# A change to a kernel

A Trainium2 kernel in raw Bass. Each change is traced through the code before it is run; then its result is given, and at the end why.

## The inputs

From the reference program:

~~~python
D_MODEL = 1024
BATCH = 1
SEQ = 512
DEPTH = 2
GRID_W = 64
CTX_LEN = 256
MLA_HEADS = 8
MLA_NOPE = 64
MLA_ROPE = 32
MLA_V = 64
MLA_QK = MLA_NOPE + MLA_ROPE
MLA_WIDTH = MLA_HEADS * MLA_V
Q_RANK = 256
KV_RANK = 128
SC_WIDTH = 256
SC_K = 3
CF_WIDTH = 256
CF_K = 31
D_MIX = MLA_WIDTH + SC_WIDTH + CF_WIDTH
IN_SPLITS = (Q_RANK, KV_RANK, MLA_ROPE, MLA_WIDTH, SC_WIDTH, SC_WIDTH, SC_WIDTH, SC_WIDTH, 2 * CF_WIDTH, CF_WIDTH)
D_IN = Q_RANK + KV_RANK + MLA_ROPE + MLA_WIDTH + 4 * SC_WIDTH + 3 * CF_WIDTH
ROPE_THETA = 10000.0
Q_BLOCK = 128
EPS = 1e-6
LN_EPS = 1e-5
DEPTH_2 = 1
HEAD_DIM = 64
N_HEADS_DIL = 8
N_HEADS_FOX = 8
D_DIL = N_HEADS_DIL * HEAD_DIM
D_FOX = N_HEADS_FOX * HEAD_DIM
D_MIX_2 = D_DIL + D_FOX
D_IN_2 = 3 * D_DIL + 3 * D_FOX + N_HEADS_FOX
DILATED_BRANCHES = ((128, 1), (512, 4), (2048, 16))
SEG = 128
BLOCK_Q = 128
N_BUCKETS = 32
MAX_DISTANCE = 2048
N_GROUPS = 4
EXPERTS_PER_GROUP = 8
N_EXPERTS = N_GROUPS * EXPERTS_PER_GROUP
D_EXPERT = 256
def setup_inputs(seed=0):
    out = dict(first_inputs(seed))
    for name, value in second_inputs(seed + 1).items():
        if name != "x":
            out[name + "_2"] = value
    return out
def setup_inputs(seed=0):
    import zlib
    import numpy as np
    out = dict(_drawn_inputs(seed))
    spreads = {}
    factors = {'q_norm_w': 8.0,
     'kv_norm_w': 5.466,
     'q_head_norm_w': 8.0,
     'k_head_norm_w': 8.0,
     'cf_conv_b': 3.1,
     'cf_ln_w': 4.962,
     'cf_ln_b': 4.354,
     'cf_pw_b': 3.43,
     'out_norm_dil_2': 4.054,
     'out_norm_fox_2': 3.52,
     'ffn_norm_2': 3.076,
     'b_router_group_2': 8.0,
     'b_router_expert_2': 8.0,
     'final_norm_2': 2.739}
    for name, (base, spread) in spreads.items():
        noise = np.random.default_rng([zlib.crc32(name.encode()), seed]).standard_normal(out[name].shape)
        drawn = base * np.exp(spread * noise) if base else spread * noise
        out[name] = __import__('jax').numpy.asarray(drawn.astype(out[name].dtype))
    for name, factor in factors.items():
        out[name] = (out[name] * factor).astype(out[name].dtype)
    return out
~~~

## The kernel

This version passes the check below. Parts that the changes do not touch are left out, as marked.

~~~python
from contextlib import ExitStack
import numpy as np
import concourse.bass as bass
from concourse import mybir
F32 = mybir.dt.float32
F32R = mybir.dt.float32r
I32 = mybir.dt.int32
U32 = mybir.dt.uint32
ACT = mybir.ActivationFunctionType
ALU = mybir.AluOpType
AX = mybir.AxisListType
NX = 512
# ... lines 13 to 15 left out
KT = 8
# ... lines 17 to 41 left out
N_W = W_2 + 24 + KT
# ... lines 43 to 75 left out
class Marks:
    def __init__(self, K, engine):
        self.counts, self.engine, self.n, self.apart, self.passed, self.newest = K.counts, engine, {}, {}, {}, None
# ... lines 79 to 82 left out
    def up(self, name, *key):
        base = name.split(".")[0]
        sem = f"{self.engine}_{FAMILY.get(base, base)}"
        count = self._count(sem, (name, *key), 1)
        if base not in ("hi", "lo"):
            self.newest = (sem, count)
        return self.counts.sem(sem), 1
# ... lines 90 to 131 left out
        place, before = self.places.pop(0)
# ... lines 133 to 137 left out
        place, before = self.hold(*event)
# ... lines 139 to 145 left out
    def add(self, steps, rate, wait=0):
# ... lines 147 to 186 left out
def small(K, name, l, n, i=0, cols=1):
    at = SMALL[name] + n * l + i
    return K.small[:, at:at + cols]
def setup(K, nc):
# ... lines 191 to 203 left out
    for l, a in ((0, 0), (1, 50)):
        nt = 6 if l == 0 else 4
# ... lines 206 to 240 left out
    K.place_of = plan(items, 16512, 229344)
# ... lines 242 to 246 left out
    K.sb = sb
    K.ident, K.ones, K.four = sb("ident", [128, 128]), sb("ones", [128, 128]), sb("four", [128, 32])
    K.ctab, K.stab = sb("ctab", [128, 4, 32]), sb("stab", [128, 4, 32])
    K.small, K.c2T, K.nhalf = sb("small", [128, SMALL["n"]]), sb("c2T", [128, KT, 32]), sb("nhalf", [128, 16])
    K.mod = sb("mod", [128, 2, 4, KT, 2])
    K.rope_w, K.rope_t = sb("rope_w", [128, 4, 32]), sb("rope_t", [128, 4, 4, 32])
    K.stat, K.modrow, K.small2 = sb("stat", [128, 256]), sb("modrow", [128, 512]), sb("small2", [128, SMALL2["n"]])
    K.xc = sb("xc", [128, KT, NT])
    K.wq = [sb(f"wmod0_{i}", [128, KT, 512], F32, *(("wgate2", 16384 * i - 16384) if i else ("wmod0", 0))) for i in range(3)]
    K.wg = [sb(f"wgate_{i}", [128, 2, 1024], F32, "wgate" if i < 2 else "wgate2", 8192 * (i % 2 if i < 2 else i - 2)) for i in range(6)]
    K.mod_jobs = [(l, part, c) for l, part in ((0, 2), (1, 0), (1, 1), (1, 2)) for c in range(4)]
    K.h = {(l, v): [sb(f"h{c}{p}{l}", [128, KT, n], F32R) for p in "hl"] for l in range(2) for v, (c, n) in enumerate((("x", NX), ("c", NC)))}
    K.h[2, 0] = [sb("hh2", [128, KT, NX], F32R), sb("hl2", [128, KT, NX], F32R)]
    K.acc = {(0, 0): sb("acc", [128, NX]), (0, 1): sb("accc", [128, NC])}
    for i in range(2):
        K.acc[1, i] = sb(f"acc_{i}", [128, 256], F32, "acc2", 1024 * i)
    K.x1, K.xc1 = sb("x1", [128, KT, NX]), sb("xc1", [128, KT, NC])
    K.xr = [sb(f"xr_{i}", [128, NX], F32, "xr", 4 * NX * i) for i in range(3)]
    K.tmp = {s: [sb(f"tmp{s}_{i}", [128, 816], F32, f"tmp{s}", 3264 * i) for i in range(5)] for s in "ace"}
    K.tmp["f"] = [sb(f"tmpf_{i}", [128, 512], F32, "tmpf", 2048 * i) for i in range(4)]
    K.raw = [sb(f"raw{i}", [128, 1024], F32, "raw", 4096 * i) for i in range(2)]
    weights(K)
    K.y = {}
# ... lines 270 to 278 left out
    K.psum = nc_psum
def weights(K):
    sb = K.sb
    ring = [[sb(f"w{p}{i}", [128, 1024], F32R, f"w{p}", 4096 * i) for i in range(2)] for p in ("hi", "lo")]
    K.hi, K.lo, K.w_free = [None] * N_W, [None] * N_W, [None] * N_W
# ... lines 284 to 297 left out
    before = [[[], []], [[], []]]
    for i in range(N_W):
        if i in own:
            where, n, skip, free = own[i]
            K.w_free[i] = [free, free]
            K.hi[i], K.lo[i] = (sb(f"{where}{n}{p}", [128, 1024], F32R, where, skip + 4096 * j) for j, p in enumerate("hl"))
# ... lines 304 to 306 left out
    K.lo_on_dve = (44, 45, 46, 51, 53, 55, 57) + tuple(range(58, 69)) + (83, 85, 87)
    d = K.d
    K.w_src = []
# ... lines 310 to 316 left out
def ahead(S, tiles, n=2 * N_W):
    for _ in range(n):
        if S.done < 2 * min(tiles, S.limit):
            S.split(S.done // 2, halves_of(S.done // 2)[S.done % 2])
            S.done += 1
def splits_act(S):
    K, e, q = S.K, S.e, S.q
# ... lines 324 to 329 left out
    K, e, q = S.K, S.e, S.q
# ... lines 331 to 338 left out
    K, e, q = S.K, S.e, S.q
# ... lines 340 to 350 left out
def sums_pe(S, s, before, src, event, nt, ready, first=True, done=True):
    K, e, q = S.K, S.e, S.q
    for i in range(nt):
        for w in q(*ready, ("ones",), *before):
            e.wait_ge(*w)
        m = e.matmul(s[:, i:i + 1], src[:, 128 * i:128 * i + 128], K.ones[:, 0:1], start=first and i == 0, stop=done, skip_group_check=True)
        if i == nt - 1:
            m.then_inc(*q.up(*event))
def mean_dve(S, s, ms, d, eps, ready, event):
    e, q = S.e, S.q
    for w in q(*ready):
        e.wait_ge(*w)
    e.tensor_scalar(ms, s, 1.0 / d, eps, ALU.mult, ALU.add).then_inc(*q.up(*event))
def root_pool(S, ms, rstd, n, ready, event):
    K, e, q = S.K, S.e, S.q
# ... lines 366 to 383 stand in the diff
def head_walk(S, sums=nothing, spread=nothing, quarter=nothing, columns=nothing, h=nothing, product=nothing, mod0=nothing, gates=nothing):
    S.limit = 4
    sums()
    ahead(S, 1)
    mod0(1)
    mod0(2)
    ahead(S, 2)
    quarter(0)
    spread()
    columns(0)
    mod0(3)
    ahead(S, 3)
    gates(0, 1)
    h(0)
    for c in range(4):
        if c == 3:
            ahead(S, 4)
# ... lines 401 to 412 left out
    K, e, q, d = S.K, S.e, S.q, S.K.d
# ... lines 414 to 427 left out
    head_walk(S, mod0=mod0, gates=gates)
def gate_load(S, j, ready):
    K, e, q = S.K, S.e, S.q
# ... lines 431 to 433 left out
    for w in q(*ready):
# ... lines 435 to 437 left out
def head_pe(S):
    K, e, q = S.K, S.e, S.q
    K.px = Ring(K.bank, [K.psum[:, 2048:3072], K.psum[:, 3072:4096]])
    K.ps_wide = [K.psum[:, 0:1024], K.psum[:, 1024:2048]]
    K.ps = Ring(K.bank, K.ps_wide)
    rows = {}
    def sums():
        s, before = K.px.take("mean", "x0")
        sums_pe(S, s, before, K.tmp["a"][0], ("ssq", "x0"), 6, [("sums", KT - 1)])
    def quarter(c):
        s, before = rows[c] = K.px.take("columns", c)
        for k in range(KT):
            for j in range(4):
                for w in q(("c2",), ("mod0", c), *before):
                    e.wait_ge(*w)
                m = e.matmul(s[32 * j:32 * j + 32, 0:128], K.c2T[:, k, :], K.wq[c % 3][:, k, 128 * j:128 * j + 128],
                             start=k == 0, stop=k == KT - 1, skip_group_check=True)
                if k == KT - 1 and j == 3:
# ... lines 456 to 462 stand in the diff
            e.wait_ge(*w)
        e.transpose(rows[c][0][:, 512:640], K.modrow[:, 0:128], K.ident[:, :]).then_inc(*q.up("turned0", c))
        if c == 0:
            K.head.append(K.px.hold("ev", 0, 2))
    def product(c, i):
        s, before = K.head[i]
        for k in (2 * c, 2 * c + 1):
            for part, x in (("hi", 0), ("lo", 0), ("hi", 1)):
                a = (K.hi if part == "hi" else K.lo)[i][:, 128 * k:128 * k + 128]
                for v, (o, n) in enumerate(segments(0)):
                    for w in q((part, i, k // 4), (("hh", "hl")[x], 0, v, k), *before):
# ... lines 474 to 480 left out
    head_walk(S, sums=sums, spread=spread, quarter=quarter, columns=columns, product=product)
def head_act(S):
    K, e, q = S.K, S.e, S.q
    tmp = K.tmp["a"]
    e.dma_start(K.ident[:, :], K.d["ident"]).then_inc(*q.land("ident"))
# ... lines 486 to 488 left out
    def sums():
        for k in range(KT):
            for w in q(("xc", k // 2), *([("sums", k - 4)] if k > 4 else [])):
# ... lines 492 to 498 left out
    def spread():
        for w in q(("spread", "x0", 5), ("sums", 6)):
# ... lines 501 to 508 left out
    head_walk(S, sums=sums, quarter=quarter, spread=spread, h=h)
def head_dve(S):
    K, e, q = S.K, S.e, S.q
    tmp, mod = K.tmp["a"], K.mod
    e.memset(K.ones[:, :], 1.0).then_inc(*q.up("ones"))
    e.memset(K.nhalf[:, :], -0.5).then_inc(*q.up("nhalf"))
    e.memset(K.c2T[:, :, :], 0.0).then_inc(*q.up("c2zero"))
    def sums():
        for k in range(1, KT):
            for w in q(("xsq", 0), ("xsq", k), *([("sums", k - 1)] if k > 1 else [])):
                e.wait_ge(*w)
# ... lines 520 to 526 stand in the diff
        k = slice(2 * c, 2 * c + 2)
        b = [small(K, "b_mod", 0, 24, 8 * part + 2 * c, 2).unsqueeze(2).to_broadcast([128, 2, 2]) for part in range(2)]
        nw = small(K, "norm_w", 0, 8, 2 * c, 2).unsqueeze(2).to_broadcast([128, 2, 2])
        for w in q(("turned0", c), ("small",)):
            e.wait_ge(*w)
        e.tensor_tensor(mod[:, 0, 1, k, :], view[:, 2:4, 0:2], b[1], ALU.add).then_inc(*q.up("scale0", c))
# ... lines 533 to 536 left out
    def h(c):
        for k in (2 * c, 2 * c + 1):
            t = tmp[(3, 4, 0)[k % 3]]
            for v, (o, n) in enumerate(segments(0)):
                for w in q(("scale", c), ("xc", k // 2), ("rb",), *([("hh", 0, v, k - 3), ("hl", 0, v, k - 3)] if k > 2 else [("sums", 7)])):
                    e.wait_ge(*w)
                e.scalar_tensor_tensor(t[:, o:o + n], K.xc[:, k, o:o + n], K.mod[:, 0, 1, k, v:v + 1], tmp[2][:, o:o + n], ALU.mult, ALU.mult).then_inc(*q.up("scaled", v, k))
        for k in (2 * c, 2 * c + 1):
            t = tmp[(3, 4, 0)[k % 3]]
            for v, (o, n) in enumerate(segments(0)):
# ... lines 547 to 549 left out
                e.scalar_tensor_tensor(lo[:, k, :], t[:, o:o + n], K.mod[:, 0, 0, k, v:v + 1], hi[:, k, :].bitcast(F32), ALU.add, ALU.subtract).then_inc(*q.up("hl", 0, v, k))
    head_walk(S, sums=sums, spread=spread, columns=columns, h=h)
def head_pool(S):
    K, e, q = S.K, S.e, S.q
    def sums():
        root_pool(S, K.stat[:, 0:6], K.stat[:, 8:14], 6, [("mean", "x0")], ("root", "x0"))
    head_walk(S, sums=sums)
# ... lines 557 to 562 left out
def layer_buffers(K, l):
    sb = lambda name, shape, dt=F32: K.sb(name + str(l), shape, dt)
    n_own, nt_q = layer_sizes(l)
    B = Ctx()
    B.wuq, B.wukv, B.pw, B.wkr = sb("wuq", [128, 2, 768]), sb("wukv", [128, 1024]), sb("pw", [128, 2, 256]), sb("wkr", [128, KT, 32])
    B.cqw, B.krT, B.krN = sb("cqw", [128, 3, NT]), sb("krT", [128, NT]), sb("krN", [128, 6, 32])
    B.glu, B.z = sb("glu", [128, 2, 828]), sb("z", [128, 2, 798])
    B.scp, B.scz = sb("scp", [128, 2, 772]), sb("scz", [128, 772])
    B.gate_a, B.gate_c = sb("ga", [128, 4, n_own]), sb("gc", [128, 2, n_own])
    B.qN, B.kN, B.vN = sb("qN", [128, nt_q, HEADS, QK]), sb("kN", [128, 6, HEADS, QK]), sb("vN", [128, 6, 512])
    B.tmp = K.tmp["a" if l == 0 else "c"]
    return B
def layer_walk(S, l, loads=nothing, mod=None, ctx_h=None, qkv=None, norm=None, conv=None, product=None, kr_product=nothing,
               kr_turn=nothing, sums=nothing, evict=nothing, pad=nothing, head=HEAD):
    w0, side = W_IN[l], S.side
    head = HEAD if l == 0 else 0
    S.limit = W_OUT[l] + 2
    if l and ctx_h:
        side.add(ctx_h, 1)
    ahead(S, w0 + head + 2)
# ... lines 583 to 586 left out
    def beside(at):
        for j in range(KT // 2):
            side.gap()
            if j % 2:
                ahead(S, w0 + at + 3, 1)
    for at, (name, i) in enumerate(TILES):
# ... lines 593 to 605 left out
        if at >= head:
            ahead(S, w0 + at + 2)
            (product or beside)(at)
            for which in later:
                sums(which)
# ... lines 611 to 625 left out
    K, e, q, d = S.K, S.e, S.q, S.K.d
    B = layer_buffers(K, l)
# ... lines 628 to 646 left out
    layer_walk(S, l, loads=loads, mod=mod(), head=HEAD)
def layer_pe(S, l):
    K, e, q = S.K, S.e, S.q
    B = layer_buffers(K, l)
    n_own, nt_q = layer_sizes(l)
    w0 = W_IN[l]
    everything = [(0, NX), (NX, NC)]
    def mod():
        for n, (_, _, c) in enumerate(K.mod_jobs):
# ... lines 656 to 667 left out
            if c == 3:
                for r in range(4):
                    for w in q(("modrow", n // 4)):
                        e.wait_ge(*w)
                    m = e.transpose(s[:, 512 + 128 * r:640 + 128 * r], K.modrow[:, 128 * r:128 * r + 128], K.ident[:, :])
# ... lines 673 to 677 left out
    def three(s, before, cols, m, part_of, ready, event, half_event=None):
        for k in range(KT):
            for part, x in ((0, 0), (0, 1), (1, 0)):
                a = part_of(part, k)
                for v, (o, n) in enumerate(cols):
                    for w in q(*ready(part, k // 4), (("hh", "hl")[x], l, v, k), *before):
# ... lines 684 to 694 left out
        s, before = K.ps.take("ev", l, at)
        three(s, before, everything if TILES[at][0] == "ckv" else segments(l), 128,
              lambda part, k: (K.hi, K.lo)[part][i][:, 128 * k:128 * k + 128], lambda part, h: [(("hi", "lo")[part], i, h)], ("prod", i), ("prod_half", i))
    def kr_product():
        s, before = K.ps.take("ev", l, KR)
        for kk in range(2):
            for x in range(2):
                for v, (o, n) in enumerate(everything):
                    for j in range(4):
                        k = 2 * j + kk
                        for w in q(("wkr", l), (("hh", "hl")[x], l, v, k), *before):
# ... lines 706 to 712 left out
    def sums(which):
        s, before = K.px.take("mean", l, which)
        f = 4 if which == "cq" else 2
        sums_pe(S, s, before, B.tmp[f], ("ssq", l, which), nt_q if which == "cq" else 6, [("csum", l) if which == "cq" else ("ev", l, AT["ckv", 0])])
    def kr_turn():
        s, before = K.px.take("krN", l)
# ... lines 719 to 727 left out
    def qkv():
        yield
        for i in range(6):
            n = 6 * l + i
            cols = slice(128 * i, 128 * i + 128)
            if i < nt_q:
# ... lines 734 to 750 left out
    def norm():
        zc = [(c, n, c if c == 0 else c + 30) for c, n in segments(l)]
        s, before = K.px.take("centred", l, 1)
        for j, (c, n, o) in enumerate(zc):
            for k in range(2):
                for w in q(("conv", l, 0, 30), ("conv", l, 1, 30), *before):
                    e.wait_ge(*w)
                m = e.matmul(s[:, c:c + n], K.ones[:, :], B.z[:, k, o:o + n], start=k == 0, stop=k == 1)
# ... lines 759 to 761 left out
        turn_pe(S, l, K.px, B, 0, 1, 0, 6)
        yield
        yield
        s, before = K.px.take("mean", l, "z")
        sums_pe(S, s, before, B.tmp[3], ("ssq", l, "z"), n_own // 128, [("zsq", l)])
        yield
        turn_pe(S, l, K.px, B, 0, 0, 0, nt_q)
# ... lines 769 to 775 stand in the diff
        for f in range(2):
            s, before = K.px.take("pw_out", l, f)
            for j, (c, n, o) in enumerate(zc):
                for k in range(2):
                    for w in q(("zs", l, 0), ("zs", l, 1), ("pw", l), *before):
                        e.wait_ge(*w)
                    m = e.matmul(s[:, c:c + n], B.pw[:, k, 128 * f:128 * f + 128], B.z[:, k, o:o + n], start=k == 0, stop=k == 1)
# ... lines 783 to 785 left out
    layer_walk(S, l, mod=mod(), ctx_h=S.ctx_h, qkv=qkv(), norm=norm(), product=product, kr_product=kr_product, kr_turn=kr_turn, sums=sums, evict=evict)
def layer_act(S, l):
    K, e, q = S.K, S.e, S.q
    B, tmp = layer_buffers(K, l), layer_buffers(K, l).tmp
    n_own, nt_q = layer_sizes(l)
    w0, stat = W_IN[l], K.stat
# ... lines 792 to 809 left out
    def evict(at, name, i):
# ... lines 811 to 821 left out
        elif name == "glu" and i >= 2:
# ... lines 823 to 825 left out
            e.activation(tmp[i - 2][:, 0:n_own], s[:, 0:n_own], ACT.Sigmoid).then_inc(*q.up("ev", l, at))
        elif name == "sc_in":
            for w in q(("u", l, 0) if i else ("ev", l, AT["glu", 0])):
                e.wait_ge(*w)
            e.activation(tmp[0][:, 0:n_own], s[:, 0:n_own], ACT.Copy).then_inc(*q.up("ev", l, at))
        elif name == "gb":
            for w in q(("ev", l, AT["sc_c", i])):
                e.wait_ge(*w)
            e.activation(tmp[0][:, 0:n_own], s[:, 0:n_own], ACT.Silu).then_inc(*q.up("ev", l, at))
            split_y_act(S, l, 4 + i, tmp[1], ("u", l, i), after(f"products{l}"))
        elif name in ("ga", "gc"):
            for w in q(*after(f"gates{l}")):
                e.wait_ge(*w)
            e.activation((B.gate_a if name == "ga" else B.gate_c)[:, i, :], s[:, 0:n_own], ACT.Silu).then_inc(*q.up("ev", l, at))
    def qkv():
# ... lines 841 to 845 left out
        for i in range(6):
            n = 6 * l + i
            if i < nt_q:
                q4 = K.bank["qc", n][:, :].rearrange("p (c n) -> p c n", c=2)[:, :, 0:384]
                for w in q(("qmm", n), ("root", l, "cq"), ("qss", n - 1) if i else ("ssq", l, "ckv")):
# ... lines 851 to 856 left out
            for w in q(("kvmm", n), ("root", l, "ckv"), ("kss", n - 1) if i else ("csum", l)):
# ... lines 858 to 865 left out
    def norm():
# ... lines 867 to 869 left out
        for k in range(2):
            for j, (c, n, o) in enumerate(zc):
                for w in q(("centred", l, k) if j == len(zc) - 1 else ("centring", l, k), ("qss", 6 * l + nt_q - 1), ("kss", 6 * l + 5)):
# ... lines 873 to 879 left out
        turned_act(S, l, A, 0, 0, 0, n_own, free)
# ... lines 881 to 894 left out
    layer_walk(S, l, mod=mod(), ctx_h=S.ctx_h, qkv=qkv(), norm=norm(), kr_product=kr_product, kr_turn=kr_turn, evict=evict)
def split_y_act(S, l, k, src, ready, free):
    K, e, q = S.K, S.e, S.q
# ... lines 898 to 902 left out
    K, e, q = S.K, S.e, S.q
# ... lines 904 to 908 left out
def layer_dve(S, l):
    K, e, q = S.K, S.e, S.q
    B, tmp = layer_buffers(K, l), layer_buffers(K, l).tmp
    n_own, nt_q = layer_sizes(l)
    w0, stat = W_IN[l], K.stat
    width, wide = (798, 770) if l == 0 else (512, 512)
    def mod():
        for n, (of, part, c) in enumerate(K.mod_jobs):
# ... lines 917 to 930 left out
            if part == 1:
                nw = small(K, "norm_w", of, 8, 0, 8).unsqueeze(2).to_broadcast([128, KT, 2])
# ... lines 933 to 947 left out
    def sums(which):
        nt, ms = (nt_q, stat[:, 16:16 + nt_q]) if which == "cq" else (6, stat[:, 24:30])
        mean_dve(S, K.bank["mean", l, which][:, 0:nt], ms, 256 if which == "cq" else 128, EPS, [("ssq", l, which), *begin_of(l)], ("mean", l, which))
# ... lines 951 to 983 left out
    def qkv():
        yield
        for i in range(6):
            n = 6 * l + i
            at = 64 + 64 * (i % 2)
            ss, rs, ff = stat[:, at:at + 16], stat[:, at + 16:at + 32], stat[:, at + 32:at + 48]
            yield
            earlier = [("kn", n - 2), ("k_rope", n - 2)] if n > 1 else []
            if i < nt_q:
# ... lines 993 to 1001 left out
            lo = 0 if i < nt_q else 8
# ... lines 1003 to 1009 left out
            for w in q(("qk_root", n), ("root", l, "ckv")):
                e.wait_ge(*w)
            e.tensor_scalar(ff[:, 8:16], rs[:, 8:16], stat[:, 8 + i:9 + i], None, ALU.mult).then_inc(*q.up("kf", n))
            if i < nt_q:
                for w in q(("root", l, "cq")):
                    e.wait_ge(*w)
                e.tensor_scalar(ff[:, 0:8], rs[:, 0:8], stat[:, i:i + 1], None, ALU.mult).then_inc(*q.up("qf", n))
            for w in q(("kf", n), ("kc", n)):
                e.wait_ge(*w)
            e.tensor_tensor(B.kN[:, i, :, 0:64], B.kN[:, i, :, 0:64], ff[:, 8:16].unsqueeze(2).to_broadcast([128, 8, 64]), ALU.mult).then_inc(*q.up("kn", n))
            if i < nt_q:
                for w in q(("qf", n), ("qc", n)):
                    e.wait_ge(*w)
                e.tensor_tensor(B.qN[:, i, :, :], B.qN[:, i, :, :], ff[:, 0:8].unsqueeze(2).to_broadcast([128, 8, QK]), ALU.mult).then_inc(*q.up("qn", n))
    def norm():
# ... lines 1025 to 1033 left out
                e.scalar_tensor_tensor(B.z[:, k, o:o + n], s[:, c:c + n], -1.0 / 256, B.z[:, k, o:o + n], ALU.mult, ALU.add).then_inc(
                    *q.up(*(("centred", l, k) if j == len(zc) - 1 else ("centring", l, k))))
        yield
        turned_dve(S, l, A, 0, 1, 0, NT, [])
        yield
        nt = n_own // 128
# ... lines 1040 to 1046 stand in the diff
        s = K.bank["normed", l, 1]
        for k in range(2):
            for j, (c, n, o) in enumerate(zc):
                for w in q(("spread", "z", l, nt - 1), ("z2", l, k, j)):
                    e.wait_ge(*w)
                e.tensor_tensor(B.z[:, k, o:o + n], B.z[:, k, o:o + n], s[:, c:c + n], ALU.mult).then_inc(
# ... lines 1053 to 1056 left out
        for f in range(2):
            for w in q(("pwmm", l, f), ("ev", l, AT["gc", f]), ("u", l, 1), ("yh", l, len(zc) - 1, 5), ("yl", l, len(zc) - 1, 5)):
                e.wait_ge(*w)
            e.scalar_tensor_tensor(tmp[f][:, 0:n_own], K.bank["pw_out", l, f][:, 0:n_own], small(K, "pw_b", l, 2, f), B.gate_c[:, f, :],
                                   ALU.add, ALU.mult).then_inc(*q.up("pw_out", l, f))
            yield
    layer_walk(S, l, mod=mod(), ctx_h=S.ctx_h, qkv=qkv(), norm=norm(), conv=conv, sums=sums, evict=evict)
def layer_pool(S, l):
    K, e, q = S.K, S.e, S.q
    B, tmp = layer_buffers(K, l), layer_buffers(K, l).tmp
    n_own, nt_q = layer_sizes(l)
    stat = K.stat
# ... lines 1069 to 1076 left out
    def evict(at, name, i):
        if (name, i) == ("cq", 1):
            nn = n_own
# ... lines 1080 to 1082 left out
        elif name == "gb":
            for w in q(("ev", l, at), ("ev", l, AT["sc_b", i])):
                e.wait_ge(*w)
            e.tensor_tensor(tmp[1][:, 0:n_own], tmp[1][:, 0:n_own], tmp[0][:, 0:n_own], ALU.mult).then_inc(*q.up("u", l, i))
            split_y_pool(S, l, 4 + i, tmp[1], ("u", l, i), after(f"products{l}"))
    def sums(which):
        nt, ms, rs = (nt_q, stat[:, 16:16 + nt_q], stat[:, 0:nt_q]) if which == "cq" else (6, stat[:, 24:30], stat[:, 8:14])
        root_pool(S, ms, rs, nt, [("mean", l, which)], ("root", l, which))
    def rope(x, cs, sn, o, ready, event):
        for a in range(2):
            for w in q(*ready, ("rope_t", l, 3)):
# ... lines 1094 to 1101 left out
    def weighed(x, r, ready, event):
        for w in q(*ready, ("rope_w", l)):
            e.wait_ge(*w)
        e.tensor_tensor(x, x, K.rope_w[:, r, :].unsqueeze(1).to_broadcast([128, x.shape[1], 32]), ALU.mult).then_inc(*q.up(*event))
# ... lines 1106 to 1109 left out
    def rope_queries(i, ready):
        x = B.qN[:, i, :, 64:96]
        if i >= 4:
            return weighed(x, 0, ready, ("q_rope", 6 * l + i))
        cs, sn = (K.rope_t[:, r, i, :].unsqueeze(1).to_broadcast([128, 8, 32]) for r in range(2))
        rope(x, cs, sn, tmp[4][:, 0:256].rearrange("p (h c) -> p h c", c=32), ready, ("q_rope", 6 * l + i))
    def qkv():
        for i, tab in ((0, K.ctab), (1, K.stab), (2, K.ctab), (3, K.stab)):
            for w in q(("rope_w", l), ("ctab",), ("stab",)):
                e.wait_ge(*w)
            e.tensor_tensor(K.rope_t[:, i, :, :], tab[:, :, :], K.rope_w[:, i, :].unsqueeze(1).to_broadcast([128, 4, 32]), ALU.mult).then_inc(*q.up("rope_t", l, i))
        yield
        for i in range(6):
            n = 6 * l + i
            at = 64 + 64 * (i % 2)
            ss, rs = stat[:, at:at + 16], stat[:, at + 16:at + 32]
            yield
            lo = 0 if i < nt_q else 8
            for w in q(("qk_mean", n), ("nhalf",), *([("kn", n - 2), ("k_rope", n - 2)] if n > 1 else [])):
                e.wait_ge(*w)
            e.tensor_tensor(rs[:, lo:16], ss[:, lo:16], K.nhalf[:, lo:16], ALU.pow).then_inc(*q.up("qk_root", n))
# ... lines 1131 to 1138 left out
            e.tensor_tensor(B.kN[:, i, :, 64:96], B.krN[:, i:i + 1, :].to_broadcast([128, 8, 32]),
                            rs[:, 8:16].unsqueeze(2).to_broadcast([128, 8, 32]), ALU.mult).then_inc(*q.up("k_rope", n))
            if i < nt_q:
                rope_queries(i, [("qn", n), *([("q_rope", n - 1)] if i else [])])
        K.counts.at["roped", l] = K.counts.at["k_rope", 6 * l + 5] if l else K.counts.at["q_rope", 5]
    def norm():
# ... lines 1145 to 1147 left out
        e.tensor_tensor(tmp[3][:, 0:n_own], tmp[3][:, 0:n_own], tmp[2][:, 0:n_own], ALU.add).then_inc(*q.up("zsq", l))
        yield
        yield
        nt = n_own // 128
        root_pool(S, stat[:, 40:40 + nt], stat[:, 48:48 + nt], nt, [("mean", l, "z")], ("root", l, "z"))
# ... lines 1153 to 1157 left out
    layer_walk(S, l, loads=loads, ctx_h=S.ctx_h, qkv=qkv(), norm=norm(), evict=evict, sums=sums, pad=pad)
# ... lines 1159 to 1165 left out
def attention_walk(S, l, turn=nothing, rest=nothing, scores=nothing, normalise=nothing, turn_p=nothing, values=nothing):
# ... lines 1167 to 1208 left out
def attention_buffers(K, l):
    per, units, due = attention_order(l)
    n_own, _ = layer_sizes(l)
# ... lines 1212 to 1214 left out
    A.qT, A.kT = ([[K.sb(f"{name}{l}_{b}{p}", [128, n], F32R) for p in "hl"] for b in range(2)] for name, n in (("qT", n_own), ("kT", NT)))
# ... lines 1216 to 1218 left out
    A.S = K.bank.get(("places of scores", l))
# ... lines 1220 to 1236 left out
    K, e, q = S.K, S.e, S.q
    s, before = places.take("turned_lo", l, h, which, t0)
# ... lines 1239 to 1246 left out
    K, e, q = S.K, S.e, S.q
# ... lines 1248 to 1253 left out
    K, e, q = S.K, S.e, S.q
# ... lines 1255 to 1261 left out
    K, e, q = S.K, S.e, S.q
# ... lines 1263 to 1267 left out
def attention_pe(S, l):
    K, e, q = S.K, S.e, S.q
    K.bank["places of scores", l] = [place for place, _ in K.ps.places]
    s_free = [before for _, before in K.ps.places]
    A, B = attention_buffers(K, l), layer_buffers(K, l)
    units, per = A.units, A.per
    K.G = Ring(K.bank, [])
    K.G.places = [(place[:, 512 * i:512 * i + 512], before) for place, before in K.px.places for i in range(2)]
# ... lines 1276 to 1278 left out
    def scores(u):
# ... lines 1280 to 1284 left out
        for n, (t, outs) in enumerate(jobs):
            for p, (qpart, kpart) in enumerate(((0, 0), (0, 1), (1, 0))):
                a = A.qT[b][qpart][0:QK, 128 * t:128 * t + 128]
                for j, (o, c, w_) in enumerate(outs):
                    ready = [(("turned_hi", "turned_lo")[qpart], l, h, 0, i // 4 * 4 if h else 0), (("turned_hi", "turned_lo")[kpart], l, h, 1, 4 if h and c >= NX else 0)]
# ... lines 1290 to 1305 left out
        s, before = K.G.take("gated", l, u)
# ... lines 1307 to 1317 left out
    attention_walk(S, l, turn=turn, scores=scores, turn_p=turn_p, values=values)
    done = {i: before for place, before in K.G.places for i in range(4) if place is g_places[i]}
    K.px.places = [(place, (*done[2 * j], *done[2 * j + 1])) for j, (place, _) in enumerate(K.px.places)]
    K.ps.places = [(A.S[u % 2], (("weights", l, u),)) for u in (len(units) - 2, len(units) - 1)]
def attention_act(S, l):
    K, e, q = S.K, S.e, S.q
# ... lines 1324 to 1350 left out
    attention_walk(S, l, turn=turn, scores=scores, turn_p=turn_p, values=values)
# ... lines 1352 to 1417 left out
def attention_sp(S, l):
    K, e, q = S.K, S.e, S.q
    if l == 0:
        for w in q(("zeros",)):
            e.wait_ge(*w)
        e.dma_start(K.ybuf.rearrange("(p c) n -> p c n", c=8), K.sb("zero", [128, D])[:, :].unsqueeze(1).to_broadcast([128, 8, D])).then_inc(*q.land("zero"))
# ... lines 1424 to 1430 left out
def out_walk(S, l, product=nothing, step=nothing, h_steps=None, middle=nothing):
    S.limit = W_OUT[l] + KT
    for s in range(2):
        for f in range(KT):
# ... lines 1435 to 1440 left out
            if s and f < 2:
                S.limit += 1
                ahead(S, S.limit)
# ... lines 1444 to 1535 left out
class NextH:
    def __init__(self, K, l, s):
        v, c, n = out_passes(l)[s]
        self.nt, self.n, self.c = n // 128, n, 0 if l == 0 else c
        self.key = (l + 1, s)
        self.h = K.h[1, s] if l == 0 else K.h[2, 0]
        self.x = (lambda k: (K.x1, K.xc1)[s][:, k, :]) if l == 0 else (lambda k: K.x1[:, k, c:c + n])
# ... lines 1543 to 1549 stand in the diff
    K = S.K
    H = NextH(K, l, s)
    place, before = K.px.take("mean", "h", *H.key)
# ... lines 1553 to 1559 stand in the diff
def next_h_act(S, l, s):
    K, e, q = S.K, S.e, S.q
    H = NextH(K, l, s)
    yield
    yield
    for k in range(KT):
        hi = H.h[0][:, k, H.c:H.c + H.n]
        for w in q(("scaled_h", *H.key, k), *H.free):
            e.wait_ge(*w)
        if l == 0:
            e.activation(hi, H.tmp[k][:, 0:H.n], ACT.Identity, bias=K.mod[:, 1, 0, k, s:s + 1]).then_inc(*q.up("hh", *H.key, k))
        else:
            e.activation(hi, H.tmp[k][:, 0:H.n], ACT.Copy).then_inc(*q.up("hh", *H.key, k))
        yield
def next_h_dve(S, l, s):
    K, e, q = S.K, S.e, S.q
# ... lines 1576 to 1582 stand in the diff
        weight = K.mod[:, 1, 1, k, s:s + 1] if l == 0 else K.small2[:, k:k + 1]
        for w in q(("spread", "h", *H.key, H.nt - 1), *([("mod_columns", 1), ("mod_scale", 1)] if l == 0 else [("small2",)]), ("x", l, s, k),
                   *([("hh", *H.key, k - 3), ("hl", *H.key, k - 3)] if k > 2 else [("hl", *H.key[:1], s - 1, KT - 1)] if s else [])):
            e.wait_ge(*w)
        e.scalar_tensor_tensor(H.tmp[k][:, 0:H.n], H.x(k), weight, place[:, 0:H.n], ALU.mult, ALU.mult).then_inc(*q.up("scaled_h", *H.key, k))
        if l == 0 and k:
            next_h_lo(S, H, k - 1)
        if l == 0 and k == KT - 1:
            next_h_lo(S, H, k)
        yield
def next_h_lo(S, H, k):
    K, e, q = S.K, S.e, S.q
    hi, lo = (p[:, k, H.c:H.c + H.n] for p in H.h)
    for w in q(("hh", *H.key, k), *H.free):
        e.wait_ge(*w)
    e.scalar_tensor_tensor(lo, H.tmp[k][:, 0:H.n], K.mod[:, 1, 0, k, H.s:H.s + 1], hi.bitcast(F32), ALU.add, ALU.subtract).then_inc(*q.up("hl", *H.key, k))
def next_h_pool(S, l, s):
    K, e, q = S.K, S.e, S.q
    H = NextH(K, l, s)
    root_pool(S, H.ms, H.rs, H.nt, [("mean", "h", *H.key)], ("root", "h", *H.key))
    yield
    yield
    for k in range(KT):
        for j in ([k - 1] if k else []) + ([k] if k == KT - 1 else []):
            if l:
                hi, lo = (p[:, j, H.c:H.c + H.n] for p in H.h)
                for w in q(("scaled_h", *H.key, j), ("hh", *H.key, j), *H.free):
                    e.wait_ge(*w)
                e.tensor_tensor(lo, H.tmp[j][:, 0:H.n], hi.bitcast(F32), ALU.subtract).then_inc(*q.up("hl", *H.key, j))
# ... lines 1612 to 1614 left out
def second_buffers(K):
# ... lines 1616 to 1625 left out
    C.y = [[sb(f"y2{p}{g}", [128, 4, NX], F32R) for p in "hl"] for g in "df"]
# ... lines 1627 to 1629 left out
def v_walk(S, product=nothing, copy=nothing, h_steps=None, turn=nothing):
    S.limit = W_2 + 8
    for i in range(2):
        for kk in range(8):
            ahead(S, W_2 + kk + 3)
# ... lines 1635 to 1649 left out
def v_pe(S):
    K, e, q = S.K, S.e, S.q
    places = {}
    def product(i, kk, t):
# ... lines 1654 to 1658 left out
        for j in range(2):
            k = 2 * k2 + j
            for x, part in ((0, 0), (1, 0), (0, 1)):
                for w in q((("hi", "lo")[part], W_2 + kk, j), (("hh", "hl")[x], 2, i, k), *before):
# ... lines 1663 to 1670 left out
    def turn(t):
        s, before = (K.ps, K.px)[t // 2].take("xN", t)
        for k in range(KT):
            for w in q(("x", 1, t // 2, KT - 1), *before):
                e.wait_ge(*w)
            m = e.transpose(s[:, 128 * k:128 * k + 128], K.x1[:, k, 128 * t:128 * t + 128], K.ident[:, :])
# ... lines 1677 to 1813 left out
def second_pe(S):
# ... lines 1815 to 1848 left out
    def scores(g):
# ... lines 1850 to 1856 left out
        for j in range(n):
            for odd, (s, before) in enumerate(places):
                r = slice(64 * odd, 64 * odd + 64)
                if j < 3:
                    a, b, ready = terms[j]
                    a, b = a[r, c], b[r, 0:w_]
                else:
                    a, b, ready = C.sel[r, 2 * (p - 4) + odd, :], C.fC[r, 0:w_], [("sel",), ("fC", 2 * odd), ("fC", 2 * odd + 1)]
# ... lines 1865 to 1987 left out
def second_dve(S):
# ... lines 1989 to 2034 left out
    def scores(g):
        p, i = divmod(g, T2)
        n = 128 * (i + 1)
        for odd, u in enumerate((2 * g, 2 * g + 1)):
            P, h, c0 = C.P[u % 6], 2 * p + odd, 192 + 8 * (u % 8)
            tab, ready = (C.tri, ("tri",)) if p >= 4 else (C.tab[h % 4], ("tab", h))
# ... lines 2041 to 2286 left out
def last_act(S):
# ... lines 2288 to 2300 left out
    def rows(t):
        for w in q(("row_root", t)):
            e.wait_ge(*w)
        e.activation(R.h2[t % 3][:, :], C.xN[:, t, :], ACT.Copy, scale=R.rs[:, t:t + 1]).then_inc(*q.up("row", t))
# ... lines 2305 to 2323 left out
def last_dve(S):
# ... lines 2325 to 2328 left out
    def weights():
        for w in q(("wr",), ("small2",), *after("last")):
            e.wait_ge(*w)
        e.tensor_tensor(R.wr[:, :, :], R.wr[:, :, :], K.small2[:, 17:25].unsqueeze(2).to_broadcast([128, KT, 36]), ALU.mult).then_inc(*q.up("wr2"))
# ... lines 2333 to 2350 left out
    def logits(t, c):
        if c:
            for w in q(("logitsmm", t), ("row_root", t), ("rc",)):
                e.wait_ge(*w)
            e.scalar_tensor_tensor(R.L[:, t, :], K.bank["logits", t][:, 0:36], R.rs[:, t:t + 1], const("bias", 36), ALU.mult, ALU.add).then_inc(*q.up("logits", t))
    def choose(t):
# ... lines 2357 to 2382 left out
        e.tensor_tensor_reduce(groups, groups, key4.unsqueeze(2).to_broadcast([128, 4, 8]), 1.0, -3.0e38, ALU.add, ALU.max, v1).then_inc(*done("v1"))
# ... lines 2384 to 2432 left out
    def place(last):
# ... lines 2434 to 2451 left out
        e.tensor_tensor_scan(R.inc[:, 1:NE + 1], K.ones[:, 0:NE], R.nb, 0.0, ALU.mult, ALU.add).then_inc(*done("inc"))
        e.tensor_tensor(R.H, at3, along(const("past128", NE), T2), ALU.is_gt).then_inc(*done("H1"))
# ... lines 2454 to 2457 left out
        e.tensor_tensor(R.H, R.H, along(R.past, T2), ALU.mult).then_inc(*done("H2"))
# ... lines 2459 to 2461 left out
        e.tensor_tensor(flat(R.G), flat(R.G), flat(R.H), ALU.add).then_inc(*done("G3"))
# ... lines 2463 to 2506 left out
def last_pool(S):
    K, e, q = S.K, S.e, S.q
    R = last_buffers(K)
    def squares(t):
        for w in q(("row_mean", t), *after("last")):
            e.wait_ge(*w)
        e.tensor_tensor(R.rs[:, t:t + 1], R.ms[:, t:t + 1], K.nhalf[:, 0:1], ALU.pow).then_inc(*q.up("row_root", t))
# ... lines 2514 to 2778 left out
def experts_sp(S):
# ... lines 2780 to 2788 left out
    def rezero():
        for w in q(("tail.zeros",), *[("yin", t) for t in range(T2)]):
            e.wait_ge(*w)
        e.dma_start(K.ybuf.rearrange("(p c) n -> p c n", c=8), E.yin[0][:, 0, :].unsqueeze(1).to_broadcast([128, 8, D])).then_inc(*q.land("rezeroed"))
# ... lines 2793 to 2828 left out
    def up(job, xt, j, free):
        s, before = take(*ev("he", job))
        x, ws = E.XT, weights_of(K, E, job)
        n = 128 // len(ws)
        for k in range(KT):
            for i, (gu, loaded, _, _) in enumerate(ws):
                o = slice(n * i, n * i + n)
                for w in q(ev("XT", job, 0), ev("XT", job, 1), loaded, *before):
                    e.wait_ge(*w)
                m = e.matmul(s[o, :], x[:, k, o], gu[:, k, :], start=k == 0, stop=k == KT - 1, skip_group_check=True)
                if k == KT - 1 and i == len(ws) - 1:
                    m.then_inc(*q.up(*ev("up", job)))
# ... lines 2841 to 2898 left out
    def up(job, xt, j, free):
        for w in q(ev("up", job), *free):
            e.wait_ge(*w)
        e.activation(E.he[j][:, :], K.bank[ev("he", job)][:, 0:256], ACT.Silu).then_inc(*q.up(*ev("silu", job)))
# ... lines 2903 to 2920 left out
def experts_dve(S):
# ... lines 2922 to 2924 left out
    def turn_x(job, buf, xt, free):
# ... lines 2926 to 2929 left out
        e.tensor_tensor(x[:, 0:4, :], s, K.small2[:, 17:21].unsqueeze(2).to_broadcast([128, 4, 128]), ALU.mult).then_inc(*q.up(*ev("XT", job, 0)))
    def up(job, xt, j, free):
        for w in q(ev("silu", job)):
            e.wait_ge(*w)
        e.tensor_tensor(E.he[j][:, :], K.bank[ev("he", job)][:, 256:512], E.he[j][:, :], ALU.mult).then_inc(*q.up(*ev("he", job)))
# ... lines 2935 to 2982 left out
def experts_pool(S):
# ... lines 2984 to 3015 left out
    def squares(n, ready):
# ... lines 3017 to 3023 left out
        e.tensor_tensor(E.rs2[:, t:t + 1], m, K.nhalf[:, 0:1], ALU.pow).then_inc(*q.up("tail.root", n))
# ... lines 3025 to 3244 left out
~~~

## The check

Each version is built for the chip and then run in the instruction-level simulator with its race detector on. The run must end, and the outputs must be finite and agree with the reference within bounds. A version can fail by a data race, a semaphore race, a deadlock, NaN or inf, wrong values, a read of memory that it has not written, or a refusal by the build. The simulator fills memory that was never written with NaN and refuses most reads of bytes that still belong to an earlier tile. The race detector takes semaphore waits and drains, with what follows from them, as order. Queue order serves between TensorE's matmuls and transposes, except in the row-tile case below; on another engine it does not order a compute instruction's write after an earlier compute instruction's read, whatever the distance. It also counts as data races, when nothing orders them, two engines on one PSUM bank and 32-partition quadrant, reads included; two matmuls from different row tiles of one tiling mode into one bank and quadrant; and two Pool instructions in which different Q7 cores both read or both write the same 16 partitions, the cores being counted from each operand's start partition. A wait on an engine's compute instruction covers its earlier compute instructions. Most reads of SBUF or PSUM bytes last written under another tensor's name are refused, padding included.

## Change 1, to the kernel above

~~~diff
--- before.py
+++ after.py
@@ -366,18 +366,14 @@
     for w in q(*ready, ("nhalf",)):
         e.wait_ge(*w)
     e.tensor_tensor(rstd, ms, K.nhalf[:, 0:n], ALU.pow).then_inc(*q.up(*event))
-def spread_dve(S, rstd, nt, diag, ready, key):
+def spread_pe(S, s, before, nt, rstd, key, ready):
     K, e, q = S.K, S.e, S.q
     for i in range(nt):
-        for w in q(*ready, ("ident",)):
-            e.wait_ge(*w)
-        e.tensor_scalar(diag[:, 128 * i:128 * i + 128], K.ident[:, :], rstd[:, i:i + 1], None, ALU.mult).then_inc(*q.up("diag", *key, i))
-def spread_pe(S, s, before, nt, diag, key):
-    K, e, q = S.K, S.e, S.q
-    for i in range(nt):
-        for w in q(("diag", *key, i), ("ones",), *before):
-            e.wait_ge(*w)
-        e.matmul(s[:, 128 * i:128 * i + 128], K.ones[:, :], diag[:, 128 * i:128 * i + 128], start=True, stop=True).then_inc(*q.up("spread", *key, i))
+        for w in q(*ready, ("ident",), *before):
+            e.wait_ge(*w)
+        m = e.matmul(s[:, 128 * i:128 * i + 128], rstd[:, i:i + 1].to_broadcast([128, 128]), K.ident[:, :], start=True, stop=True)
+        if i == nt - 1:
+            m.then_inc(*q.up("spread", *key, i))
 HEAD = 3
 def segments(l):
     return [(0, NX), (NX, NC)] if l == 0 else [(0, NX)]
@@ -456,7 +452,7 @@
                     m.then_inc(*q.up("quarter", c))
     def spread():
         s, before = K.px.take("rb")
-        spread_pe(S, s, before, 6, K.tmp["a"][1], ("x0",))
+        spread_pe(S, s, before, 6, K.stat[:, 8:14], ("x0",), [("root", "x0")])
         K.head = [K.ps.take("ev", 0, 0), K.ps.take("ev", 0, 1)]
     def columns(c):
         for w in q(("modrow0", c), ("ident",)):
@@ -520,7 +516,8 @@
             e.tensor_tensor(tmp[0][:, 0:NT], tmp[0][:, 0:NT], tmp[(k - 1) % 4 + 1][:, 0:NT], ALU.add).then_inc(*q.up("sums", k))
         mean_dve(S, K.bank["mean", "x0"][:, 0:6], K.stat[:, 0:6], D, EPS, [("ssq", "x0")], ("mean", "x0"))
     def spread():
-        spread_dve(S, K.stat[:, 8:14], 6, tmp[1], [("root", "x0"), ("sums", 5)], ("x0",))
+        for w in q(("ident",)):
+            e.wait_ge(*w)
         e.tensor_reduce(K.four[:, :], K.ident[:, :].rearrange("p (j c) -> p c j", c=32), AX.X, ALU.add).then_inc(*q.up("four"))
     def columns(c):
         view = K.bank["columns", c][:, 512:640].rearrange("p (j r) -> p j r", j=4)
@@ -769,7 +766,7 @@
         for _ in range(1 + l):
             yield
         s, before = K.px.take("normed", l, 1)
-        spread_pe(S, s, before, n_own // 128, B.tmp[4], ("z", l))
+        spread_pe(S, s, before, n_own // 128, K.stat[:, 48:54], ("z", l), [("root", l, "z")])
         yield
         yield
         yield
@@ -1040,7 +1037,6 @@
         mean_dve(S, K.bank["mean", l, "z"][:, 0:nt], stat[:, 40:40 + nt], 256, LN_EPS, [("ssq", l, "z"), *begin_of(l)], ("mean", l, "z"))
         yield
         yield
-        spread_dve(S, stat[:, 48:54], nt, tmp[4], [("root", l, "z"), ("k_rope", 6 * l + 5), ("q_rope", 6 * l + nt_q - 1)], ("z", l))
         turned_dve(S, l, A, 0, 0, 0, n_own, [])
         for _ in range(1 + l):
             yield
@@ -1543,7 +1539,7 @@
         at = 32 * s if l == 0 else 40 * s
         self.ms, self.rs = K.stat[:, at:at + self.nt], K.stat[:, at + 8:at + 8 + self.nt]
         tmp = K.tmp["ce"[l]]
-        self.diag, self.tmp = tmp[2], [tmp[(3, 4, 2)[k % 3]] for k in range(KT)]
+        self.tmp = [tmp[(3, 4, 2)[k % 3]] for k in range(KT)]
         self.free = after(f"half{l}") if s == 0 or l else after("out0")
         self.l, self.s = l, s
 def next_h_pe(S, l, s):
@@ -1553,7 +1549,7 @@
     sums_pe(S, place, before, K.acc[l, s], ("ssq", "h", *H.key), H.nt, [("acc", l, s, KT - 1)])
     yield
     place, before = K.px.take("scaled_h", *H.key, KT - 1)
-    spread_pe(S, place, before, H.nt, H.diag, ("h", *H.key))
+    spread_pe(S, place, before, H.nt, H.rs, ("h", *H.key), [("root", "h", *H.key)])
     yield
     for _ in range(KT):
         yield
@@ -1576,7 +1572,6 @@
     H = NextH(K, l, s)
     mean_dve(S, K.bank["mean", "h", *H.key][:, 0:H.nt], H.ms, D, EPS, [("ssq", "h", *H.key), *H.free], ("mean", "h", *H.key))
     yield
-    spread_dve(S, H.rs, H.nt, H.diag, [("root", "h", *H.key)] + ([("hl", *H.key[:1], s - 1, KT - 1)] if s else []), ("h", *H.key))
     yield
     place = K.bank["scaled_h", *H.key, KT - 1]
     for k in range(KT):
~~~

### Trace

1. Hunks in order.
 - `spread_dve` is deleted. `spread_pe` takes `rstd` and `ready`; its stationary operand is `rstd[:, i:i + 1].to_broadcast([128, 128])`, its moving operand `K.ident`, and only trip nt-1 increments "spread".
 - `head_pe.spread`: 6 matmuls from `K.stat[:, 8:14]`, waiting ("root", "x0").
 - `head_dve.spread`: the diag writes to tmp[1] go; a wait on ("ident",) stands before the `K.four` reduce.
 - `layer_pe.norm`: spread from `K.stat[:, 48:54]`, waiting ("root", l, "z").
 - `layer_dve.norm`: `spread_dve` into tmp[4] goes, with its waits on root, k_rope and q_rope.
 - `NextH`: `self.diag` (tmp[2]) goes.
 - `next_h_pe`: spread from `H.rs`, waiting ("root", "h", *H.key).
 - `next_h_dve`: the diag call goes; both yields stay.

2. Arithmetic. A matmul is lhsT.T @ rhs. Before, ones.T @ diag gave out[m, n] = sum over k of 1 * rstd[k] * I[k, n] = rstd[n]. Now lhsT[k, m] = rstd[k] for every m, and rhs[k, n] = I[k, n], so out[m, n] = rstd[n] again. Trip i=0 fills columns 0:128, i=3 fills 384:512, i=5 fills 640:768 of a 1024-column place. No output crosses the bank edge at 512. Each has `start=True` and no later accumulation; by the Trainium skill's PSUM page a first matmul clears bits over the bank and not data, so columns from earlier trips keep their values. Same values result.

3. Operand legality. stat and ident are both F32 in SBUF, partitions 0 to 127, 128 stationary columns. The stationary pattern is one row step on dim 0, then step 0 with count 128. The skill's SBUF page says that dim 0 gives the partitions and each later dim is an element step along the partition; step 0 is an element step. Fast weight load, whose step range is restricted, excludes fp32. Start addresses are multiples of 4. No printed fact opposes it; the builder's own checks on a stationary step of 0 are not printed, which leaves a small residue.

4. Who writes the new reads? `root_pool(S, K.stat[:, 0:6], K.stat[:, 8:14], 6, [("mean", "x0")], ("root", "x0"))` writes stat 8:14 on Pool, and PE waits that very event. For z, Pool writes `stat[:, 48:48 + nt]` with event ("root", l, "z"); the loop uses i < nt, so with nt=4 columns 52 and 53 of the slice are never touched. For h, Pool writes `H.rs` with ("root", "h", *H.key). ident comes from ACT's DMA with event ("ident",), waited on each trip. All reads are of written bytes under the name stat or ident.

5. Do the consumers name an event that still exists? `head_act.spread` waits ("spread", "x0", 5), and nt=6 gives i=5. The layer DVE waits ("spread", "z", l, nt - 1). `next_h_dve` waits ("spread", "h", *H.key, H.nt - 1). In each the last trip is marked, and the check says that a wait on an engine's compute instruction covers its earlier compute instructions. So unmarked trips 0 to nt-2 are covered. No printed line waits a smaller index or "diag" any more.

6. PSUM reuse in the head. PE takes "mean x0" from px place 0, "columns 0" from place 1, then "rb" from place 0 again, with `before` the release of the mean. DVE's `mean_dve` reads place 0 before incrementing that. PE waits `*before` on every trip, so the first spread write follows the DVE read. Between PE matmuls, queue order serves; all are full 128-row operands.

7. Is a later write to rstd unordered with PE's new read? stat 8:14 is next written by Pool in layer 0 as `stat[:, 8:14]` for ckv. Pool waits ("mean", 0, "ckv"); DVE's mean waits ("ssq", 0, "ckv"), a PE increment issued after the head's spread. That covers the spread reads. stat 48 is next written in layer 1's z root, behind mean z, behind PE's ssq z of layer 1. `NextH` at l=1, s=1 has at=40, so rs is 48:50, again behind its own PE ssq. For l=0, s=1, rs is 40:42, and layer 1's z mean on DVE writes 40:44 after ("ssq", 1, "z"). Every overwrite passes through a later PE instruction.

8. Which waits did DVE lose? In the head, root x0 and sums 5. DVE's `h` waits ("rb",), set by ACT after spread, which waits root; tmp[0], [3], [4] are guarded by rb and ("sums", 7). PE's read of tmp[0] for ssq precedes spread on PE. The reduce into four reads ident, now with its own wait; without it that read would have lost its order.

9. In the layer, does anything after the deleted call lean on k_rope or q_rope? The next call is `turned_dve(S, l, A, 0, 0, 0, n_own, [])`, with an empty list as its last argument. Its body is left out. It produces the low part of qT beside `turned_act(S, l, A, 0, 0, 0, n_own, free)`, which receives the free list; the turned tiles come from PE's `turn_pe` over nt_q tiles of qN, finished by q_rope. The order is expected through those, though their lines are left out. tmp[4] itself is no longer written by DVE, so the rope scratch guard has nothing to guard. The z multiply waits spread and z2; the pw writes go to tmp[0] and tmp[1] with their own waits.

10. Pool's repeated use of stat 40: root z(0) reads 40:46, and Pool later writes 40:42 for the context h. Queue order would not suffice, but DVE waits ("spread", "z", 0, 5), which follows root z, before it later increments the mean that Pool waits on. That chain closes the write after read.

11. In `next_h_dve`, `H.free` is waited in `mean_dve`, still present. The removed ("hl", ..., s-1, KT-1) reappears for k ≤ 2 in `else [("hl", *H.key[:1], s - 1, KT - 1)] if s`. So at s=1 tmp[3], tmp[4] and tmp[2] are each protected on first write. tmp[2] at k=2 no longer waits on a diag reader, as none exists.

12. Deadlock: PE waits root where it waited on diag, and diag itself waited root. An intermediate hop disappears and no new cycle arises. Yield counts are unchanged in all generators.

13. The riskiest access is PE's direct read of stat columns, closed by the root waits before it and by the ssq-to-mean-to-root chain after it. The residue is the left-out `turned_dve` body and the builder's view of a step-0 stationary operand. A pass is forecast.

Verdict before the run: it passes the check (chance of passing: 83 in 100).

### Result

The version passed the check.

## Why change 1 passed

A near version failed with a data race:

~~~text
RaceCondition: Single-core race (core 0)
READ(ident_49) without proper synchronization with prior op WRITE(ident_49) that updates s_ident to 16, but this READ only waited on s_ident >= 0. The prior op is SDMA packets on HWDGE queue of Activation (qActDynamicHW) engines 0,1,2,3,4,5,6,7,8,9,10,11,12,13,14,15 (#0 on engine 0).
Prior Instruction I-9237 : ACT DMACopy out=[dt.float32@ident_49_set:[[128, 128], [1, 128]]] in=[dt.float32@in_ident_dram_set:[[128, 128], [1, 128]]] queue=qActDynamicHW mode=Copy oob_is_err=True cce_op=AluOpType.bypass single_packet=False ant_dge_precooked=True  update:S[s_ident]+=16
[cut]
~~~

From that version to this one:

~~~diff
--- before.py
+++ after.py
@@ -381,7 +381,7 @@
     S.limit = 4
     sums()
+    ahead(S, 1)
     mod0(1)
     mod0(2)
-    ahead(S, 1)
     ahead(S, 2)
     quarter(0)
@@ -517,4 +517,6 @@
         mean_dve(S, K.bank["mean", "x0"][:, 0:6], K.stat[:, 0:6], D, EPS, [("ssq", "x0")], ("mean", "x0"))
     def spread():
+        for w in q(("ident",)):
+            e.wait_ge(*w)
         e.tensor_reduce(K.four[:, :], K.ident[:, :].rearrange("p (j c) -> p c j", c=32), AX.X, ALU.add).then_inc(*q.up("four"))
     def columns(c):
~~~

The place that could most easily have broken is DVE's reduce into `K.four`, which reads `K.ident[:, :]`. ACT's `e.dma_start(K.ident[:, :], K.d["ident"]).then_inc(*q.land("ident"))` writes those bytes. Before the change, `spread_dve` ran ahead of the reduce on the same engine and waited `("ident",)` itself; deleting it takes that wait away. The new `for w in q(("ident",)):` in `head_dve.spread` puts it back.

The near version lacks those two lines. Its message names a READ of `ident_49` that "only waited on s_ident >= 0", against the ACT DMACopy I-9237 that raises `s_ident` to 16. The reading instruction is cut from the message, but the code leads to the DVE reduce: PE's `spread_pe` waits `("ident",)` on every trip, and the version passes once DVE waits right before the reduce. The other difference moves `ahead(S, 1)` past two `mod0` calls only, and DVE's `head_walk` call passes no `mod0`, so DVE's order is the same in both versions.

The deciding rule, from the check and the message, is that a DMA write on an HWDGE queue, as here, and an engine's read need a semaphore wait between them; the Trainium skill's DMA page agrees that only the full 16 means all data landed.

The rest holds because PE waits the root event before reading `rstd`, and the one increment, on trip nt-1, is the event the printed consumers wait for.

The trace in hindsight. The forecast was right. Step 8 decided it: it lists the waits that left DVE with `spread_dve` and sees that the reduce "reads ident, now with its own wait; without it that read would have lost its order", which is what the near run shows. Step 9 rested on the left-out body of `turned_dve` ("The order is expected through those"), and step 3 left open the builder's view of a step-0 stationary operand. The pass settles both for the build and the simulator; a chip was not run.

To carry over. When a block that waited on a DMA's semaphore is removed from one engine's stream, check each later read of that DMA's destination on the same engine for a wait of its own, since it may have leaned on the removed one.
